# A change to a kernel

A Trainium2 kernel in Tile. Each change is traced through the code before it is run; then its result is given, and at the end why.

## The reference

~~~python
import jax, jax.numpy as jnp
from jax import lax
import numpy as np
D_MODEL = 1024
BATCH = 1
SEQ = 512
DEPTH = 2
N_A = DEPTH // 2
N_B = DEPTH - N_A
POOL_WINDOWS = (2, 4, 8, 16)
POOL_GROUPS = len(POOL_WINDOWS)
GC = D_MODEL // POOL_GROUPS
N_HEADS = 16
HEAD_DIM = D_MODEL // N_HEADS
D_FF = 4 * D_MODEL
Q_BLOCK = 128
EPS = 1e-6
kernel_name = "yoco_pool_stickbreak_trunk"
def rms_norm(x, g):
    xf = x.astype(jnp.float32)
    y = xf * lax.rsqrt(jnp.mean(xf * xf, axis=-1, keepdims=True) + EPS)
    return (y * g.astype(jnp.float32)).astype(x.dtype)
def pool_mixer(h, w_grp, scale):
    B, S, D = h.shape
    hf = h.astype(jnp.float32)
    cp = jnp.concatenate([jnp.zeros((B, 1, D), jnp.float32), lax.cumsum(hf, axis=1)], axis=1)
    pos = jnp.arange(S, dtype=jnp.int32)
    outs = []
    for g, w in enumerate(POOL_WINDOWS):
        sl = slice(g * GC, (g + 1) * GC)
        upper = cp[:, 1:, sl]
        lower = jnp.concatenate([jnp.zeros((B, w - 1, GC), jnp.float32), cp[:, :S + 1 - w, sl]], axis=1)
        count = jnp.minimum(pos + 1, w).astype(jnp.float32)[None, :, None]
        outs.append((upper - lower) / count - hf[:, :, sl])
    y = jnp.stack(outs, axis=2)
    y = jnp.einsum('bsgc,gcd->bsgd', y, w_grp.astype(jnp.float32)).reshape(B, S, D)
    return (y * scale.astype(jnp.float32)).astype(h.dtype)
def stick_breaking_attention(q, k, v):
    S = q.shape[2]
    inv_sqrt_d = 1.0 / float(np.sqrt(HEAD_DIM))
    outs = []
    for i in range(S // Q_BLOCK):
        kv_len = (i + 1) * Q_BLOCK
        q_blk = q[:, :, i * Q_BLOCK:kv_len]
        k_blk = k[:, :, :kv_len]
        v_blk = v[:, :, :kv_len]
        z = jnp.einsum('bhqd,bhkd->bhqk', q_blk, k_blk,
                       preferred_element_type=jnp.float32) * inv_sqrt_d
        t_idx = i * Q_BLOCK + jnp.arange(Q_BLOCK, dtype=jnp.int32)[:, None]
        s_idx = jnp.arange(kv_len, dtype=jnp.int32)[None, :]
        mask = s_idx < t_idx
        log1m = jnp.where(mask, -jax.nn.softplus(z), 0.0)
        excl = lax.cumsum(log1m, axis=3, reverse=True) - log1m
        a = jnp.where(mask, jnp.exp(jax.nn.log_sigmoid(z) + excl), 0.0)
        outs.append(jnp.einsum('bhqk,bhkd->bhqd', a, v_blk.astype(jnp.float32)))
    return jnp.concatenate(outs, axis=2).astype(q.dtype)
def sq_relu_mlp(h, w_up, w_down):
    u = jnp.matmul(h, w_up)
    return jnp.matmul(jnp.square(jax.nn.relu(u)), w_down)
def setup_inputs(seed: int = 0) -> dict:
    key = jax.random.key(seed)
    ks = jax.random.split(key, 16)
    D, HD = D_MODEL, N_HEADS * HEAD_DIM
    nrm = lambda k, shape, fan_in: jax.random.normal(k, shape, jnp.float32) * (fan_in ** -0.5)
    gain = lambda k, shape: 1.0 + 0.05 * jax.random.normal(k, shape, jnp.float32)
    return {
        "x": jax.random.normal(ks[0], (BATCH, SEQ, D), jnp.float32),
        "pool_w": nrm(ks[1], (N_A, POOL_GROUPS, GC, GC), GC),
        "pool_scale": 0.5 + jax.random.uniform(ks[2], (N_A, D), jnp.float32),
        "w_q": nrm(ks[3], (N_B, D, HD), D),
        "w_kv": nrm(ks[4], (D, 2 * HD), D),
        "kv_norm_g": gain(ks[5], (D,)),
        "w_o": nrm(ks[6], (N_B, HD, D), HD),
        "w_up": nrm(ks[7], (DEPTH, D, D_FF), D),
        "w_down": nrm(ks[8], (DEPTH, D_FF, D), D_FF),
        "mix_pre_g": gain(ks[9], (DEPTH, D)),
        "mix_post_g": gain(ks[10], (DEPTH, D)),
        "mlp_pre_g": gain(ks[11], (DEPTH, D)),
        "mlp_post_g": gain(ks[12], (DEPTH, D)),
    }
def reference(x, pool_w, pool_scale, w_q, w_kv, kv_norm_g, w_o, w_up, w_down,
              mix_pre_g, mix_post_g, mlp_pre_g, mlp_post_g):
    B, S, D = x.shape
    HD = N_HEADS * HEAD_DIM
    k = v = None
    for layer in range(DEPTH):
        h = rms_norm(x, mix_pre_g[layer])
        if layer < N_A:
            m = pool_mixer(h, pool_w[layer], pool_scale[layer])
        else:
            j = layer - N_A
            q = jnp.matmul(h, w_q[j]).reshape(B, S, N_HEADS, HEAD_DIM).transpose(0, 2, 1, 3)
            o = stick_breaking_attention(q, k, v)
            m = jnp.matmul(o.transpose(0, 2, 1, 3).reshape(B, S, HD), w_o[j])
        x = x + rms_norm(m, mix_post_g[layer])
        h = rms_norm(x, mlp_pre_g[layer])
        x = x + rms_norm(sq_relu_mlp(h, w_up[layer], w_down[layer]), mlp_post_g[layer])
        if layer == N_A - 1:
            kv = jnp.matmul(rms_norm(x, kv_norm_g), w_kv).reshape(B, S, 2, N_HEADS, HEAD_DIM)
            k = kv[:, :, 0].transpose(0, 2, 1, 3)
            v = kv[:, :, 1].transpose(0, 2, 1, 3)
    return x
_drawn_inputs = setup_inputs
def setup_inputs(seed=0):
    import zlib
    import numpy as np
    out = dict(_drawn_inputs(seed))
    spreads = {}
    factors = {}
    for name, (base, spread) in spreads.items():
        noise = np.random.default_rng([zlib.crc32(name.encode()), seed]).standard_normal(out[name].shape)
        drawn = base * np.exp(spread * noise) if base else spread * noise
        out[name] = __import__('jax').numpy.asarray(drawn.astype(out[name].dtype))
    for name, factor in factors.items():
        out[name] = (out[name] * factor).astype(out[name].dtype)
    return out
~~~

## The kernel

This version passes the check below.

~~~python
from contextlib import ExitStack
from functools import partial
import numpy as np
import concourse.bass as bass
import concourse.tile as tile
from concourse import mybir
from concourse._compat import with_exitstack
F32 = mybir.dt.float32
F32R = mybir.dt.float32r
U32 = mybir.dt.uint32
ACT = mybir.ActivationFunctionType
ALU = mybir.AluOpType
P = 128
D = 1024
S = 512
T = S // P
KC = D // P
FF = 4096
NJ = FF // P
GRP = 4
HEADS = 16
HD = 64
PAIRS = HEADS // 2
WINDOWS = (2, 4, 8, 16)
EPS = 1e-6
TS = [slice(t * P, (t + 1) * P) for t in range(T)]
NS = [slice(0, 512), slice(512, 1024)]
SEG = {3: (0, 512), 2: (512, 384), 1: (896, 256), 0: (1152, 128)}
NSEG = 1280
MIX_ORDER = [(w[0], int(w[1])) for w in "n0 n1 p0 p1 m0 n2 p2 m1 n3 p3 m2 t0 m3 t1".split()]
ON_POOL = {("up", 0, j) for j in range(4)}
ATT_ORDER = [
    (w[0], int(w[1]))
    for w in "V0 P0 S0 P1 M0 S1 P2 V1 M1 S2 P3 O0 M2 S3 P4 V2 M3 S4 P5 O1 M4 S5 P6 V3 M5 S6 P7 M6 S7 O2 M7 O3".split()
]
R_MIX_POST0, R_MLP_PRE0, R_MLP_POST0, R_MIX_POST1, R_MLP_PRE1, R_MLP_POST1, R_SCALE = range(7)
C_MIX_PRE0, C_KV, C_MIX_PRE1 = range(3)
@with_exitstack
def trunk(ctx, tc, x, consts, gcol, grow, pw, wup, wdn, wq, wk, wv, wo, out):
    nc = tc.nc
    pool = lambda name, bufs=1, **kw: ctx.enter_context(tc.tile_pool(name=name, bufs=bufs, **kw))
    keep = pool("keep")
    work = pool("work")
    wts = pool("wts")
    psum = pool("psum", 8, space=bass.MemoryType.PSUM)
    nc.scalar.preload_act_table_set("sigmoid_and_others")
    uid = [0]
    def name(s):
        uid[0] += 1
        return f"{s}{uid[0]}"
    def ps():
        return psum.tile([P, 512], F32, tag="ps", name=name("ps"))
    xt = [keep.tile([P, D], F32, tag=f"x{t}", name=f"x{t}") for t in range(T)]
    ident = keep.tile([P, P], F32, tag="ident", name="ident")
    gc = keep.tile([P, 3 * KC], F32, tag="gc", name="gc")
    nc.sync.dma_start(xt[0], x[TS[0], :])
    mhalf = keep.tile([P, 1], F32, tag="mhalf", name="mhalf")
    nc.vector.memset(mhalf, -0.5)
    def xn_tile():
        return work.tile([P, D], F32, tag="xn", bufs=3, name=name("xn"))
    def gain_row(r):
        t = work.tile([P, D], F32, tag="grow", bufs=2, name=name("grow"))
        nc.sync.dma_start(t, grow[r : r + 1, :].broadcast_to((P, D)))
        return t
    def weight(src, scaled=None, where=None, on=nc.vector):
        raw = wts.tile([P, D], F32, tag="raw", bufs=2, name=name("raw"))
        nc.sync.dma_start(raw, src)
        if scaled is not None:
            scaled(raw)
        from_pool, bufs = where or (wts, 4)
        hi = from_pool.tile([P, D], F32R, tag="whi", bufs=bufs, name=name("whi"))
        nc.scalar.copy(hi, raw)
        lo = from_pool.tile([P, D], F32R, tag="wlo", bufs=bufs, name=name("wlo"))
        on.tensor_tensor(out=lo, in0=raw, in1=hi.bitcast(F32), op=ALU.subtract)
        return hi, lo
    def gains(lo, n):
        def scaled(raw):
            v = raw.rearrange("p (k c) -> p k c", k=n)
            g = gc[:, lo : lo + n].rearrange("p (k o) -> p k o", o=1)
            nc.gpsimd.tensor_tensor(out=v, in0=v, in1=g.broadcast_to((P, n, D // n)), op=ALU.mult)
        return scaled
    queue, made, ahead, dn_pool = [], {}, 4, [None]
    def want(key, src, scaled=None):
        queue.append((key, src, scaled))
    def get(key):
        while key not in made or (
            queue and len(made) < ahead and (queue[0][0][0] != "dn" or dn_pool[0] is not None)
        ):
            k, src, scaled = queue.pop(0)
            on = nc.gpsimd if k in ON_POOL else nc.vector
            made[k] = weight(src, scaled, (dn_pool[0], 4) if k[0] == "dn" else None, on)
        return made.pop(key)
    for l in range(2):
        if l == 1:
            for what, i in ATT_ORDER:
                if what == "V":
                    for h in range(2):
                        want(("v", i, h), wv[i, h], gains(C_KV * KC + 4 * h, 4))
                elif what == "P":
                    want(("q", i), wq[i], gains(C_MIX_PRE1 * KC, KC))
                    want(("k", i), wk[i], gains(C_KV * KC, KC))
                elif what == "O":
                    for c in (2 * i, 2 * i + 1):
                        want(("o", c), wo[c])
        for j in range(GRP):
            want(("up", l, j), wup[l, j])
        for g in range(0, NJ, GRP):
            ups = [j for j in range(g + GRP, g + 2 * GRP) if j < NJ]
            for j in ups[:1]:
                want(("up", l, j), wup[l, j])
            for j in range(g, g + GRP):
                want(("dn", l, j), wdn[l, j])
            for j in ups[1:]:
                want(("up", l, j), wup[l, j])
    def split(src, hi, lo):
        nc.scalar.copy(hi, src)
        nc.vector.tensor_tensor(out=lo, in0=src, in1=hi.bitcast(F32), op=ALU.subtract)
    def rstd_of(t, halves, junk):
        st = keep.tile([P, 4], F32, tag=f"stat{t}", bufs=4, name=name("stat"))
        for n in range(2):
            nc.scalar.activation(
                junk[:, NS[n]], halves[n], ACT.Square, scale=D**-0.5, accum_out=st[:, n : n + 1]
            )
        nc.vector.tensor_scalar(
            out=st[:, 2:3], in0=st[:, 0:1], scalar1=st[:, 1:2], scalar2=EPS, op0=ALU.add, op1=ALU.add
        )
        nc.gpsimd.tensor_tensor(out=st[:, 3:4], in0=st[:, 2:3], in1=mhalf, op=ALU.pow)
        return st[:, 3:4]
    def halves_of(x):
        return [x[:, NS[n]] for n in range(2)]
    def mm3(dst, ah, al, bh, bl, start, stop):
        nc.tensor.matmul(dst, ah, bh, start=start, stop=False)
        nc.tensor.matmul(dst, ah, bl, start=False, stop=False)
        nc.tensor.matmul(dst, al, bh, start=False, stop=stop)
    xnh = keep.tile([P, KC, S], F32R, tag="xnh", name="xnh")
    xnl = keep.tile([P, KC, S], F32R, tag="xnl", name="xnl")
    def residual(t, y, scaled, gpost, junk):
        r = rstd_of(t, y, junk)
        for n in range(2):
            nc.vector.tensor_tensor(out=scaled[:, NS[n]], in0=y[n], in1=gpost[:, NS[n]], op=ALU.mult)
        for n in range(2):
            nc.vector.scalar_tensor_tensor(
                out=xt[t][:, NS[n]], in0=scaled[:, NS[n]], scalar=r, in1=xt[t][:, NS[n]],
                op0=ALU.mult, op1=ALU.add,
            )
    pending = {}
    def need(*tiles):
        for t in tiles:
            if t in pending:
                pending.pop(t)()
    def normed(t, gpre, xn):
        r = rstd_of(t, halves_of(xt[t]), xn)
        for n in range(2):
            if gpre is None:
                nc.vector.tensor_scalar(
                    out=xn[:, NS[n]], in0=xt[t][:, NS[n]], scalar1=r, scalar2=None, op0=ALU.mult
                )
            else:
                nc.vector.scalar_tensor_tensor(
                    out=xn[:, NS[n]], in0=xt[t][:, NS[n]], scalar=r, in1=gpre[:, NS[n]],
                    op0=ALU.mult, op1=ALU.mult,
                )
        def transposed():
            for h in range(2):
                pt = ps()
                for c in range(4):
                    nc.tensor.transpose(pt[:, TS[c]], xn[:, (4 * h + c) * P : (4 * h + c + 1) * P], ident)
                v = pt.rearrange("p (k c) -> p k c", k=4)
                split(v, xnh[:, 4 * h : 4 * h + 4, TS[t]], xnl[:, 4 * h : 4 * h + 4, TS[t]])
        pending[t] = transposed
    def contract(lhs, w, y, first, done):
        for t in range(T):
            for n in range(2):
                pd = ps()
                for c, ((lh, ll), (wh, wl)) in enumerate(zip(lhs, w)):
                    mm3(
                        pd, lh[:, TS[t]], ll[:, TS[t]], wh[:, NS[n]], wl[:, NS[n]],
                        c == 0, c == len(lhs) - 1,
                    )
                if first:
                    nc.scalar.copy(y[t][:, NS[n]], pd)
                else:
                    nc.vector.tensor_tensor(
                        out=y[t][:, NS[n]], in0=pd, in1=y[t][:, NS[n]], op=ALU.add
                    )
            if done is not None:
                done(t)
                need(t - 2)
    def y_tiles():
        return [work.tile([P, D], F32, tag=f"y{t}", name=name(f"y{t}")) for t in range(T)]
    def mlp(l, mp, done):
        dn_pool[0] = mp
        y = y_tiles()
        squares = []
        def up(j):
            pu = ps()
            up_block(pu, get(("up", l, j)), slice(0, S))
            squares.append(relu_squared(mp, pu))
        need(0, 1)
        first = [(ps(), get(("up", l, j))) for j in range(GRP)]
        for pu, w in first:
            up_block(pu, w, slice(0, S // 2))
        need(2, 3)
        for pu, w in first:
            up_block(pu, w, slice(S // 2, S))
            squares.append(relu_squared(mp, pu))
        for g in range(NJ // GRP):
            last = g == NJ // GRP - 1
            if not last:
                up((g + 1) * GRP)
            w = [get(("dn", l, g * GRP + j)) for j in range(GRP)]
            contract(squares[:GRP], w, y, g == 0, (lambda t: done(t, y[t])) if last else None)
            del squares[:GRP]
            if not last:
                for j in range(1, GRP):
                    up((g + 1) * GRP + j)
        dn_pool[0] = None
    def up_block(pu, w, cols):
        wh = w[0].rearrange("p (k c) -> p k c", k=KC)
        wl = w[1].rearrange("p (k c) -> p k c", k=KC)
        for k in range(KC):
            nc.tensor.matmul(pu[:, cols], wh[:, k, :], xnh[:, k, cols], start=k == 0, stop=False)
            nc.tensor.matmul(pu[:, cols], wh[:, k, :], xnl[:, k, cols], start=False, stop=False)
            nc.tensor.matmul(pu[:, cols], wl[:, k, :], xnh[:, k, cols], start=False, stop=k == KC - 1)
    def relu_squared(mp, pu):
        a = mp.tile([P, S], F32, tag="a", bufs=2, name=name("a"))
        nc.scalar.activation(a, pu, ACT.Relu)
        rf = mp.tile([P, S], F32, tag="rf", bufs=2, name=name("rf"))
        nc.vector.tensor_tensor(out=rf, in0=a, in1=a, op=ALU.mult)
        rh = mp.tile([P, S], F32R, tag="rh", bufs=6, name=name("rh"))
        rl = mp.tile([P, S], F32R, tag="rl", bufs=6, name=name("rl"))
        split(rf, rh, rl)
        return rh, rl
    with tc.tile_pool(name="mix0", bufs=1, reuse_waits="tile") as mp:
        cst = mp.tile([P, 12 * P], F32, tag="cst", name="cst")
        band = lambda kind, g: cst[:, (kind * 4 + g) * P : (kind * 4 + g + 1) * P]
        nc.sync.dma_start(cst, consts[:, P:])
        nc.sync.dma_start(xt[1], x[TS[1], :])
        nc.sync.dma_start(gc, gcol)
        scale = mp.tile([P, D], F32, tag="scale", name="scale")
        nc.sync.dma_start(scale, grow[R_SCALE : R_SCALE + 1, :].broadcast_to((P, D)))
        def pool_gains(i, raw):
            for b in range(4):
                k, g = C_MIX_PRE0 * KC + 4 * i + b, 2 * i + b // 2
                w = raw[:, b * 256 : (b + 1) * 256]
                nc.vector.scalar_tensor_tensor(
                    out=w, in0=w, scalar=gc[:, k : k + 1], in1=scale[:, g * 256 : (g + 1) * 256],
                    op0=ALU.mult, op1=ALU.mult,
                )
        wpool = [weight(pw[i], partial(pool_gains, i)) for i in range(2)]
        nc.sync.dma_start(ident, consts[:, :P])
        gpost = gain_row(R_MIX_POST0)
        nc.sync.dma_start(xt[2], x[TS[2], :])
        gpre = gain_row(R_MLP_PRE0)
        nc.sync.dma_start(xt[3], x[TS[3], :])
        xs, ys = {}, {}
        def scaled(t):
            xs[t] = mp.tile([P, D], F32, tag=f"xs{t}", name=f"xs{t}")
            r = rstd_of(t, halves_of(xt[t]), xs[t])
            nc.scalar.mul(xs[t], xt[t], r)
        def pooled(t):
            yh = mp.tile([P, D], F32R, tag="yh", bufs=2, name=f"yh{t}")
            yl = mp.tile([P, D], F32R, tag="yl", bufs=2, name=f"yl{t}")
            for h in range(2):
                py = ps()
                for c in range(4):
                    cb = 4 * h + c
                    cs = slice(cb * P, (cb + 1) * P)
                    nc.tensor.matmul(
                        py[:, TS[c]], xs[t][:, cs], band(0 if t == 0 else 1, cb // 2),
                        start=True, stop=t == 0,
                    )
                    if t:
                        nc.tensor.matmul(
                            py[:, TS[c]], xs[t - 1][:, cs], band(2, cb // 2), start=False, stop=True
                        )
                split(py, yh[:, NS[h]], yl[:, NS[h]])
            ys[t] = yh, yl
        def mixed(t):
            yh, yl = ys.pop(t)
            m = []
            for h in range(2):
                pm = ps()
                for g in (2 * h, 2 * h + 1):
                    wh, wl = wpool[h]
                    o = pm[:, (g % 2) * 256 : (g % 2) * 256 + 256]
                    for k in range(2):
                        cs = slice((2 * g + k) * P, (2 * g + k + 1) * P)
                        ws = slice(((g % 2) * 2 + k) * 256, ((g % 2) * 2 + k) * 256 + 256)
                        mm3(o, yh[:, cs], yl[:, cs], wh[:, ws], wl[:, ws], k == 0, k == 1)
                m.append(pm)
            xn = xn_tile()
            residual(t, m, mp.tile([P, D], F32, tag="m", bufs=2, name=f"m{t}"), gpost, xn)
            normed(t, gpre, xn)
        for step, t in MIX_ORDER:
            {"n": scaled, "p": pooled, "m": mixed, "t": need}[step](t)
    with tc.tile_pool(name="mlp0", bufs=1, reuse_waits="tile") as mp:
        gpost0 = gain_row(R_MLP_POST0)
        def done0(t, y):
            xn = xn_tile()
            residual(t, halves_of(y), y, gpost0, xn)
            normed(t, None, xn)
        mlp(0, mp, done0)
    with tc.tile_pool(name="att", bufs=1, reuse_waits="tile") as ap:
        gpost1 = gain_row(R_MIX_POST1)
        gpre1 = gain_row(R_MLP_PRE1)
        def values(u):
            w = [get(("v", u, h)) for h in range(2)]
            v = ap.tile([P, T, 4, 2, HD], F32R, tag="v", bufs=2, name=name("v"))
            for s in range(T):
                need(s)
                pv = ps()
                for k in range(KC):
                    c = slice((k % 4) * 256, (k % 4) * 256 + 256)
                    mm3(
                        pv[:, :256], xnh[:, k, TS[s]], xnl[:, k, TS[s]],
                        w[k // 4][0][:, c], w[k // 4][1][:, c], k == 0, k == KC - 1,
                    )
                pv4 = pv[:, :256].rearrange("p (h d) -> p h d", h=4)
                nc.scalar.copy(v[:, s, :, 0, :], pv4)
                nc.vector.tensor_tensor(
                    out=v[:, s, :, 1, :], in0=pv4, in1=v[:, s, :, 0, :].bitcast(F32), op=ALU.subtract
                )
            return v
        def project(key):
            w = get(key)
            pq = ps()
            up_block(pq, w, slice(0, S))
            return pq
        def qk_tile(tag):
            return ap.tile([P, S], F32R, tag=tag, name=name(tag))
        half = [slice(0, HD), slice(HD, P)]
        def queries_keys(p):
            pq = project(("q", p))
            qs, ks = [], []
            for a in range(2):
                q, own, other = qk_tile(f"q{a}"), half[a], half[1 - a]
                nc.scalar.copy(q[own, :], pq[own, :])
                nc.vector.tensor_tensor(
                    out=q[other, :], in0=pq[own, :], in1=q[own, :].bitcast(F32), op=ALU.subtract
                )
                qs.append(q)
            pk = project(("k", p))
            kl = qk_tile("kl")
            for a in range(2):
                k, own, other = qk_tile(f"k{a}"), half[a], half[1 - a]
                nc.scalar.copy(k[own, :], pk[own, :])
                nc.scalar.copy(k[other, :], pk[own, :])
                nc.vector.tensor_tensor(
                    out=kl[own, :], in0=pk[own, :], in1=k[own, :].bitcast(F32), op=ALU.subtract
                )
                ks.append(k)
            return qs, ks, kl
        def weights(qk, a):
            q, k, kl, own = qk[0][a], qk[1][a], qk[2], half[a]
            w = ap.tile([P, NSEG], F32, tag="w", bufs=2, name=name("w"))
            u = ap.tile([P, NSEG], F32, tag="u", bufs=2, name=name("u"))
            for tiles, at in (((3,), 0), ((2,), 512), ((1, 0), 896)):
                pz = ps()
                o = 0
                for i in tiles:
                    n = max(256, (i + 1) * P)
                    nc.tensor.matmul(pz[:, o : o + n], q[:, TS[i]], k[:, :n], start=True, stop=False)
                    nc.tensor.matmul(
                        pz[:, o : o + n], q[own, TS[i]], kl[own, :n], start=False, stop=True
                    )
                    o += n
                n = 512 if tiles == (3,) else 384
                nc.scalar.activation(u[:, at : at + n], pz[:, :n], ACT.Sigmoid, scale=-0.125)
                nc.scalar.activation(w[:, at : at + n], pz[:, :n], ACT.Sigmoid, scale=0.125)
                for i in tiles:
                    lo, n = SEG[i]
                    for m, fill in ((u, 1.0), (w, 0.0)):
                        d = m[:, lo + n - P : lo + n]
                        nc.gpsimd.affine_select(
                            out=d, in_=d, pattern=[[-1, P]], base=0, channel_multiplier=1,
                            compare_op=ALU.is_gt, fill=fill,
                        )
            for i in range(T - 1, -1, -1):
                lo, n = SEG[i]
                c = u[:, lo : lo + n][:, ::-1]
                nc.vector.tensor_tensor_scan(
                    out=c, data0=c, data1=c, initial=1.0, op0=ALU.mult, op1=ALU.min
                )
            nc.vector.tensor_tensor(
                out=w[:, : NSEG - 1], in0=w[:, : NSEG - 1], in1=u[:, 1:], op=ALU.mult
            )
            return w
        def transposed(w):
            parts = {}
            for tiles in ((0,), (1, 3), (2,)):
                pt = ps()
                c = 0
                hi = ap.tile([P, S], F32R, tag="ah", bufs=5, name=name("ah"))
                lo = ap.tile([P, S], F32R, tag="al", bufs=5, name=name("al"))
                for s in tiles:
                    parts[s] = hi, lo, c
                    for i in range(s, T):
                        at = SEG[i][0] + s * P
                        nc.tensor.transpose(pt[:, c : c + P], w[:, at : at + P], ident)
                        c += P
                split(pt[:, :c], hi[:, :c], lo[:, :c])
            return parts
        def mix(parts, v, h, o):
            po = ps()
            for s in range(T):
                c = parts[s][2]
                for n in range(2):
                    nc.tensor.matmul(
                        po[:, s * P :], v[:, s, h % 4].rearrange("p a d -> p (a d)"),
                        parts[s][n][:, c : c + S - s * P],
                        start=n == 0 and s == 0, stop=n == 1 and s == T - 1,
                    )
            own = half[h % 2]
            nc.scalar.copy(o[own, :], po[half[1], :])
            nc.vector.tensor_tensor(out=o[own, :], in0=po[half[0], :], in1=o[own, :], op=ALU.add)
        def mix_pair(p, ws, v):
            o = ap.tile([P, S], F32, tag="o", name=name("o"))
            parts = [transposed(w) for w in ws]
            for a in range(2):
                mix(parts[a], v, 2 * p + a, o)
            oh = ap.tile([P, S], F32R, tag="oh", bufs=3, name=name("oh"))
            ol = ap.tile([P, S], F32R, tag="ol", bufs=3, name=name("ol"))
            split(o, oh, ol)
            return oh, ol
        vs, os, y = {}, {}, y_tiles()
        def out_proj(u, done):
            w = [get(("o", 2 * u + c)) for c in range(2)]
            contract([os.pop(2 * u), os.pop(2 * u + 1)], w, y, u == 0, done)
        def done1(t):
            xn = xn_tile()
            residual(t, halves_of(y[t]), y[t], gpost1, xn)
            normed(t, gpre1, xn)
        ws = {}
        for what, i in ATT_ORDER:
            if what == "V":
                vs[i] = values(i)
            elif what == "P":
                ws[i] = queries_keys(i)
            elif what == "S":
                ws[i] = [weights(ws[i], a) for a in range(2)]
            elif what == "M":
                os[i] = mix_pair(i, ws.pop(i), vs[i // 2])
            else:
                out_proj(i, done1 if i == 3 else None)
    with tc.tile_pool(name="mlp1", bufs=1, reuse_waits="tile") as mp:
        gpost2 = gain_row(R_MLP_POST1)
        def done2(t, y):
            residual(t, halves_of(y), y, gpost2, xn_tile())
            nc.sync.dma_start(out[TS[t], :], xt[t])
        mlp(1, mp, done2)
def constants():
    s, t = np.arange(P)[:, None], np.arange(P)[None, :]
    eye = (s == t).astype(np.float32)
    first, later, before = [], [], []
    for w in WINDOWS:
        inside = ((s <= t) & (s > t - w)).astype(np.float32)
        first.append(inside / np.minimum(t + 1, w).astype(np.float32) - eye)
        later.append(inside / np.float32(w) - eye)
        before.append((s - P > t - w).astype(np.float32) / np.float32(w))
    return np.concatenate([eye, *first, *later, *before], axis=1).astype(np.float32)
def kernel(x, pool_w, pool_scale, w_q, w_kv, kv_norm_g, w_o, w_up, w_down,
           mix_pre_g, mix_post_g, mlp_pre_g, mlp_post_g):
    import concourse.bacc as bacc
    from concourse.bass_utils import run_bass_kernel_spmd
    a = {k: np.asarray(v) for k, v in locals().items() if not k.startswith(("bacc", "run"))}
    col = lambda g: g.reshape(KC, P).T
    blocks = lambda w, n: w.reshape(KC, P, -1, n).transpose(2, 1, 0, 3)
    wv = blocks(a["w_kv"][:, D:], 256).reshape(4, P, 2, D).transpose(0, 2, 1, 3)
    arrays = {
        "x": a["x"][0],
        "consts": constants(),
        "gcol": np.concatenate([col(a["mix_pre_g"][0]), col(a["kv_norm_g"]), col(a["mix_pre_g"][1])], 1),
        "grow": np.stack([
            a["mix_post_g"][0], a["mlp_pre_g"][0], a["mlp_post_g"][0],
            a["mix_post_g"][1], a["mlp_pre_g"][1], a["mlp_post_g"][1], a["pool_scale"][0],
        ]),
        "pw": a["pool_w"][0].reshape(2, 4, P, 256).transpose(0, 2, 1, 3).reshape(2, P, D),
        "wup": np.stack([blocks(w, P).reshape(NJ, P, D) for w in a["w_up"]]),
        "wdn": a["w_down"].reshape(2, NJ, P, D),
        "wq": blocks(a["w_q"][0], P).reshape(PAIRS, P, D),
        "wk": blocks(a["w_kv"][:, :D], P).reshape(PAIRS, P, D),
        "wv": wv,
        "wo": a["w_o"][0].reshape(PAIRS, P, D),
    }
    nc = bacc.Bacc("TRN2", target_bir_lowering=False, num_devices=1)
    given, args = {}, []
    for key, v in arrays.items():
        v = np.ascontiguousarray(v)
        given[f"in_{key}"] = v
        args.append(nc.dram_tensor(f"in_{key}", v.shape, mybir.dt.from_np(v.dtype), kind="ExternalInput").ap())
    args.append(nc.dram_tensor("out_0", (S, D), F32, kind="ExternalOutput").ap())
    with tile.TileContext(nc) as tc:
        trunk(tc, *args)
    r = run_bass_kernel_spmd(nc, [given], core_ids=[0])
    return np.asarray(r.results[0]["out_0"]).reshape(1, S, D)
~~~

## The check

Each version is built for the chip and then run in the instruction-level simulator with its race detector on. The run must end, and the outputs must be finite and agree with the reference within bounds. A version can fail by a data race, a semaphore race, a deadlock, NaN or inf, wrong values, a read of memory that it has not written, or a refusal by the build. The simulator fills memory that was never written with NaN and refuses most reads of bytes that still belong to an earlier tile. Tile gives a tile its slot at its first write; tiles of one tag take their slots in the order in which the code first writes them, while other ready work may be reordered; a deadlock over slots is found when the kernel is built. The race detector takes semaphore waits and drains, with what follows from them, as order. Queue order serves between TensorE's matmuls and transposes, except in the row-tile case below; on another engine it does not order a compute instruction's write after an earlier compute instruction's read, whatever the distance. It also counts as data races, when nothing orders them, two engines on one PSUM bank and 32-partition quadrant, reads included; two matmuls from different row tiles of one tiling mode into one bank and quadrant; and two Pool instructions in which different Q7 cores both read or both write the same 16 partitions, the cores being counted from each operand's start partition. A wait on an engine's compute instruction covers its earlier compute instructions. Most reads of SBUF or PSUM bytes last written under another tensor's name are refused, padding included.

## Change 1, to the kernel above

~~~diff
--- before.py
+++ after.py
@@ -30,8 +30,9 @@
 MIX_ORDER = [(w[0], int(w[1])) for w in "n0 n1 p0 p1 m0 n2 p2 m1 n3 p3 m2 t0 m3 t1".split()]
 ON_POOL = {("up", 0, j) for j in range(4)}
 ATT_ORDER = [
-    (w[0], int(w[1]))
-    for w in "V0 P0 S0 P1 M0 S1 P2 V1 M1 S2 P3 O0 M2 S3 P4 V2 M3 S4 P5 O1 M4 S5 P6 V3 M5 S6 P7 M6 S7 O2 M7 O3".split()
+    (w[0], int(w[1]), [int(c) for c in w[2:]])
+    for w in """V0012 P0 S0 V03 P1 T0 S1 A0 P2 V10123 T1 S2 A1 P3 O00123 T2 S3 A2 P4 V20123 T3 S4 A3
+    P5 T4 S5 A4 P6 V30123 T5 S6 A5 P7 T6 S7 A6 O1012 T7 O13 A7 E2""".split()
 ]
 R_MIX_POST0, R_MLP_PRE0, R_MLP_POST0, R_MIX_POST1, R_MLP_PRE1, R_MLP_POST1, R_SCALE = range(7)
 C_MIX_PRE0, C_KV, C_MIX_PRE1 = range(3)
@@ -92,15 +93,15 @@
         return made.pop(key)
     for l in range(2):
         if l == 1:
-            for what, i in ATT_ORDER:
-                if what == "V":
+            for what, i, part in ATT_ORDER:
+                if what == "V" and 0 in part:
                     for h in range(2):
                         want(("v", i, h), wv[i, h], gains(C_KV * KC + 4 * h, 4))
                 elif what == "P":
                     want(("q", i), wq[i], gains(C_MIX_PRE1 * KC, KC))
                     want(("k", i), wk[i], gains(C_KV * KC, KC))
-                elif what == "O":
-                    for c in (2 * i, 2 * i + 1):
+                elif what == "O" and 0 in part or what == "E":
+                    for c in range(2 * i, 2 * i + (2 if what == "O" else 4)):
                         want(("o", c), wo[c])
         for j in range(GRP):
             want(("up", l, j), wup[l, j])
@@ -134,10 +135,10 @@
         nc.tensor.matmul(dst, al, bh, start=False, stop=stop)
     xnh = keep.tile([P, KC, S], F32R, tag="xnh", name="xnh")
     xnl = keep.tile([P, KC, S], F32R, tag="xnl", name="xnl")
-    def residual(t, y, scaled, gpost, junk):
+    def residual(t, y, scaled, gpost, junk, on=nc.vector):
         r = rstd_of(t, y, junk)
         for n in range(2):
-            nc.vector.tensor_tensor(out=scaled[:, NS[n]], in0=y[n], in1=gpost[:, NS[n]], op=ALU.mult)
+            on.tensor_tensor(out=scaled[:, NS[n]], in0=y[n], in1=gpost[:, NS[n]], op=ALU.mult)
         for n in range(2):
             nc.vector.scalar_tensor_tensor(
                 out=xt[t][:, NS[n]], in0=scaled[:, NS[n]], scalar=r, in1=xt[t][:, NS[n]],
@@ -168,20 +169,24 @@
                 v = pt.rearrange("p (k c) -> p k c", k=4)
                 split(v, xnh[:, 4 * h : 4 * h + 4, TS[t]], xnl[:, 4 * h : 4 * h + 4, TS[t]])
         pending[t] = transposed
-    def contract(lhs, w, y, first, done):
-        for t in range(T):
+    def contract(lhs, w, y, first, done, tiles=range(T)):
+        last = len(lhs) - 1
+        for t in tiles:
+            pds = [ps(), ps()]
+            both = [(c, n) for n in range(2) for c in range(last + 1)]
+            if t == 0:
+                both.sort(key=lambda x: x[0] == last)
+            for c, n in both:
+                (lh, ll), (wh, wl) = lhs[c], w[c]
+                mm3(
+                    pds[n], lh[:, TS[t]], ll[:, TS[t]], wh[:, NS[n]], wl[:, NS[n]], c == 0, c == last
+                )
             for n in range(2):
-                pd = ps()
-                for c, ((lh, ll), (wh, wl)) in enumerate(zip(lhs, w)):
-                    mm3(
-                        pd, lh[:, TS[t]], ll[:, TS[t]], wh[:, NS[n]], wl[:, NS[n]],
-                        c == 0, c == len(lhs) - 1,
-                    )
                 if first:
-                    nc.scalar.copy(y[t][:, NS[n]], pd)
+                    nc.scalar.copy(y[t][:, NS[n]], pds[n])
                 else:
                     nc.vector.tensor_tensor(
-                        out=y[t][:, NS[n]], in0=pd, in1=y[t][:, NS[n]], op=ALU.add
+                        out=y[t][:, NS[n]], in0=pds[n], in1=y[t][:, NS[n]], op=ALU.add
                     )
             if done is not None:
                 done(t)
@@ -304,10 +309,12 @@
     with tc.tile_pool(name="att", bufs=1, reuse_waits="tile") as ap:
         gpost1 = gain_row(R_MIX_POST1)
         gpre1 = gain_row(R_MLP_PRE1)
-        def values(u):
-            w = [get(("v", u, h)) for h in range(2)]
-            v = ap.tile([P, T, 4, 2, HD], F32R, tag="v", bufs=2, name=name("v"))
-            for s in range(T):
+        def values(u, part):
+            if u not in vs:
+                w = [get(("v", u, h)) for h in range(2)]
+                vs[u] = w, ap.tile([P, T, 4, 2, HD], F32R, tag="v", bufs=2, name=name("v"))
+            w, v = vs[u]
+            for s in part:
                 need(s)
                 pv = ps()
                 for k in range(KC):
@@ -321,8 +328,8 @@
                 nc.vector.tensor_tensor(
                     out=v[:, s, :, 1, :], in0=pv4, in1=v[:, s, :, 0, :].bitcast(F32), op=ALU.subtract
                 )
-            return v
         def project(key):
+            need(*range(T))
             w = get(key)
             pq = ps()
             up_block(pq, w, slice(0, S))
@@ -414,35 +421,41 @@
             own = half[h % 2]
             nc.scalar.copy(o[own, :], po[half[1], :])
             nc.vector.tensor_tensor(out=o[own, :], in0=po[half[0], :], in1=o[own, :], op=ALU.add)
-        def mix_pair(p, ws, v):
+        def mix_pair(p, parts, v):
             o = ap.tile([P, S], F32, tag="o", name=name("o"))
-            parts = [transposed(w) for w in ws]
             for a in range(2):
                 mix(parts[a], v, 2 * p + a, o)
-            oh = ap.tile([P, S], F32R, tag="oh", bufs=3, name=name("oh"))
-            ol = ap.tile([P, S], F32R, tag="ol", bufs=3, name=name("ol"))
-            split(o, oh, ol)
-            return oh, ol
-        vs, os, y = {}, {}, y_tiles()
-        def out_proj(u, done):
-            w = [get(("o", 2 * u + c)) for c in range(2)]
-            contract([os.pop(2 * u), os.pop(2 * u + 1)], w, y, u == 0, done)
+            if p in (2, 3, 4):
+                both = work.tile([P, D], F32R, tag="xn", bufs=3, name=name("ohl"))
+            else:
+                both = ap.tile([P, D], F32R, tag="ohl", bufs=3, name=name("ohl"))
+            split(o, both[:, NS[0]], both[:, NS[1]])
+            return both[:, NS[0]], both[:, NS[1]]
+        vs, os, wos, y = {}, {}, {}, y_tiles()
+        def out_proj(u, n, tiles, done):
+            if u not in wos:
+                wos[u] = [get(("o", 2 * u + c)) for c in range(n)]
+            contract([os[2 * u + c] for c in range(n)], wos[u], y, u == 0, done, tiles)
         def done1(t):
             xn = xn_tile()
-            residual(t, halves_of(y[t]), y[t], gpost1, xn)
+            residual(t, halves_of(y[t]), y[t], gpost1, xn, nc.gpsimd)
             normed(t, gpre1, xn)
-        ws = {}
-        for what, i in ATT_ORDER:
+        qk, ws, parts = {}, {}, {}
+        for what, i, part in ATT_ORDER:
             if what == "V":
-                vs[i] = values(i)
+                values(i, part)
             elif what == "P":
-                ws[i] = queries_keys(i)
+                qk[i] = queries_keys(i)
             elif what == "S":
-                ws[i] = [weights(ws[i], a) for a in range(2)]
-            elif what == "M":
-                os[i] = mix_pair(i, ws.pop(i), vs[i // 2])
+                ws[i] = [weights(qk[i], a) for a in range(2)]
+            elif what == "T":
+                parts[i] = [transposed(w) for w in ws[i]]
+            elif what == "A":
+                os[i] = mix_pair(i, parts[i], vs[i // 2][1])
+            elif what == "O":
+                out_proj(i, 2, part, None)
             else:
-                out_proj(i, done1 if i == 3 else None)
+                out_proj(i, 4, range(T), done1)
     with tc.tile_pool(name="mlp1", bufs=1, reuse_waits="tile") as mp:
         gpost2 = gain_row(R_MLP_POST1)
         def done2(t, y):
~~~

### Trace

1. Hunks in order.
 - `ATT_ORDER`: gains a third field, the tile list. M splits into T (transposes) and A (mix), and O2/O3 become `E2`.
 - Queue builder: V and O are wanted only when `0 in part`; E wants four `o` chunks (tags `raw`, `whi`, `wlo`).
 - `residual`: takes an engine argument `on`.
 - `contract`: two PSUM tiles per `t`, a sort at `t == 0`, and a `tiles` list.
 - `values`: resumable through `vs[u]`. `project`: calls `need(*range(T))`.
 - `mix_pair`: `oh`/`ol` become one [P, 1024] F32R tile, in tag `ohl` or in `work` tag `xn` for p = 2, 3, 4.
 - `out_proj`: caches weights in `wos`. `done1`: passes `nc.gpsimd`. The driver loop dispatches T, A, O and E.

2. Parsing. `V0012` gives ("V", 0, [0,1,2]), `V03` gives [3], `V10123` gives i=1 with [0,1,2,3], `O1012` gives i=1 with [0,1,2], `O13` gives [3], and `P0` and `E2` give []. `"O" and 0 in part or "E"` wants o0,o1; o2,o3; and o4..o7 from `range(4, 8)`. `V03` and `O13` fall through every branch and queue nothing. Each name is wanted once.

3. Does consumption follow the queue? The queue runs V0 P0 P1 P2 V1 P3 O0 P4 V2 P5 P6 V3 P7 O1 E, then ups. The driver walks the same list, and `values` and `out_proj` call `get` only on their first piece. No key is asked for twice, so `queue.pop(0)` never meets an empty list. Closed.

4. Weight slots, `whi`/`wlo` with 4 each. At V0 the first `get` makes v00, v01, q0 and k0; the second makes q1, the fifth tile, written only when a slot frees. P0 reads q0 and k0, whose operands do not depend on q1, so slots free there. V03 still reads v00 and v01 and is not behind q1. At E, o4..o7 fill all four slots and `up 1 0` is fifth; its copy waits for a release after E's matmuls. Those matmuls need `os` and the four made weights, nothing from `up`. Its `raw` tile blocks only later weights. o6 and o7 may need the slots of o2 and o3, whose last reader is O13, before E. No cycle.

5. `contract` by hand. E, t=0: `both` starts (0,0)(1,0)(2,0)(3,0)(0,1)..(3,1), and the stable sort moves (3,0),(3,1) to the end. pds[0] opens at c=0 with `start`, and pds[1] opens in its own bank. Do interleaved groups clear each other's bits? The Trainium skill's PSUM page limits the clear to the 2 KiB bank × written quadrants, and each tile is a full bank, so no. Each closes with c=last. With two chunks the order is (0,0)(0,1)(1,0)(1,1), also sound. First writes are pds[0] then pds[1], allocation order. t=1..3 run n=0 wholly, then n=1. Evacuation is the same copy or add.

6. y tiles: O0 covers t=0..3 with `u == 0`, writing all halves. O1 adds t=0,1,2 and then t=3. E adds c=4..7 once for all t. Together heads pairs 0..7 are summed once each. `os[2*u+c]` for u=2 gives 4..7, and A7 precedes E; for u=1 it gives 2,3, made by A2 and A3. Complete.

7. v tile: S0 comes before V03, but S0 reads only q, k, kl. A0 is the first reader of `v[:, s, ...]` for s=3, and V03 wrote it. With 2 slots, V2 takes v0's slot after A1, V3 takes v1's after A3; both come later in code. `project` needs all of xnh: V0012 flushed 0..2 and `need(*range(T))` flushes tile 3 before `up_block` reads columns 384:512. Without that line P0 would read stale columns; with it, closed.

8. q/k tiles have one slot each: P1 follows S0, P2 follows S1, and P7 follows S6. u/w have two slots: S(i+1) follows T(i), up to T6 S7 and T7. `weights` takes `qk[i]`, `transposed` takes `ws[i]`, and `mix_pair` takes `parts[i]`, all set earlier.

9. `ah`/`al`: T makes six pairs against 5 slots. The sixth waits for a read in A(i), now behind S(i+1). Can S(i+1) be stuck and stop A(i)? T's sixth `pt` can hold one of 8 banks, but its PE transposes need no ah slot, so w is released. S(i+1)'s six `pz` banks drain through Sigmoid into u/w, leaving a bank for `po`. A(i)'s first `mix` reads ah 1..3 and frees them; the sixth split then runs. In the tail T7 O13 A7, O13's two tiles drain into y. No cycle.

10. `ohl` in ap: p=0,1,5,6,7 with 3 slots. 0 and 1 end at O0, before A5; 5, 6 and 7 then occupy three until E. Fits. Bytes: old 3×2048×2 = 12288, new 3×4096 = 12288, so no growth. The `xn` tag already holds 4096-byte tiles.

11. `xn` with F32R tiles for p=2,3,4, 3 slots. The done0 tiles are all transposed by P0, before A2. Both halves are fully written by `split`, lo reading hi after its copy, so reads are under the tile's own name. `both[:, NS[0]]` re-sliced by `TS[t]` stays inside 512 columns.

12. Can `done1` deadlock on xn? xn(0) and xn(1) take slots freed by os[2] and os[3], last read in O13. xn(2) comes while os[4] is still needed by E at t=3. After `done(2)`, `need(0)` emits transposes of xn(0), which free that slot without xn(2); their splits into xnh wait only for finished readers V3 and P7. The t=3 matmuls also do not read xn(2), and y[3] is a different tag. So either os[4] or xn(0) frees a slot. xn(3) takes the next one. PSUM order is pds(2), two pt, pds(3), and none wait on xn(2). Closed.

13. `nc.gpsimd` residual: in0 is `halves_of(y[t])` in `work`, gpost is an SBUF row, output is y in SBUF, all F32. Of the memories, the Trainium skill's GPSIMD page bars only PSUM. The mix0 call, whose y is PSUM, keeps the vector default. Both operands start at partition 0, so each Q7 core stays on its own 16 partitions. ACT's Square reads y before, and vector reads after; those crossings are tracked tile dependencies. The neighbouring Pool `pow` touches only the stat tile and mhalf.

14. Weighing: no fault survived. Riskiest are the xn slots shared by os[4] and `done1`, closed by `need(t - 2)` freeing xn(0) and by t=3's matmuls being independent. Next is the ah/S interleave, closed by the PSUM count in step 9. The forecast is a clean run; the residual risk is a slot deadlock.

Verdict before the run: it passes the check (chance of passing: 88 in 100).

### Result

The version passed the check.

## Why change 1 passed

A near version gave wrong values:

~~~text
output 0 (1, 512, 1024): relative error 3.150e-02 (under 2e-2 is asked for); farthest at (0, 456, 149): -0.9928028583526611 for -1.9317740201950073
~~~

From that version to this one:

~~~diff
--- before.py
+++ after.py
@@ -330,4 +330,5 @@
                 )
         def project(key):
+            need(*range(T))
             w = get(key)
             pq = ps()
~~~

It holds because every projection reads a fully refreshed `xnh` and `xnl`. `normed` only stores its transposes in `pending`. In `mlp(0, mp, done0)` the last `contract` ends with `need(t - 2)` at t=3, which flushes tile 1, so tiles 2 and 3 are still pending. `V0012` flushes tile 2 but not tile 3, and `P0` comes before `V03`. `up_block(pq, w, slice(0, S))` reads all 512 columns, so `need(*range(T))` in `project` must issue tile 3's transposes first.

In the near version that line is absent. Columns 384:512 then still hold tile 3's earlier normed rows, written for `mlp` of layer 0 under the same tile name. Nothing is unwritten, foreign or racing, so only the values can show it. `q0` and `k0` get stale rows for heads 0 and 1; `V03` then flushes the tile, so later projections are right. By the causal mask only token rows 384 to 511 should suffer directly. The message fits: relative error 3.150e-02, farthest at row 456, inside tile 3.

The rule comes from the code: a pending closure must run before its columns are read. Before the change, `values` called `need(s)` for all four tiles ahead of `P0`.

On a chip. No chip run of this version is shown, and a pass in the simulator leaves that open.

The trace in hindsight. The forecast was right. Step 7 decided it: it names the `need` line in `project` and the stale columns 384:512 that the near run confirms as wrong values.

Step 4 has one false statement: "At V0 the first `get` makes v00, v01, q0 and k0". The look-ahead in `get` had already made v00, v01 and q0 during the last `dn` gets of layer 0; the first V `get` makes only k0. The second does make q1, so the slot argument stands. Step 7 is loose where it says that "V0012 flushed 0..2": `need(t - 2)` in the last `contract` of layer 0 had already flushed tiles 0 and 1, so `V0012` flushes only tile 2. Its conclusion about tile 3 is unaffected.

The pass settles the doubts over slots in steps 4, 9 and 12: the build found no deadlock. Step 14 ranked the `xn` slots as riskiest, while the near run broke at the line closed in step 7.

To carry over. When a reorder moves a reader of a whole tile ahead of the step that flushed its last deferred part, check that the reader itself flushes every part; old data under the same name passes silently as finite wrong values.
